# A change to a kernel

A Trainium2 kernel in raw Bass. Each change is traced through the code before it is run; then its result is given, and at the end why.

## The inputs

From the reference program:

~~~python
D_MODEL = 1024
BATCH = 1
SEQ = 512
DEPTH = 2
CHUNK = 64
HGRN_BLOCK = 16
SB_BLOCK = 128
N_EVEN = (DEPTH + 1) // 2
N_ODD = DEPTH // 2
A_HEADS = 4
A_DK = 128
A_DV = 128
A_QK = A_HEADS * A_DK
A_V = A_HEADS * A_DV
B_HEADS = 4
B_HD = 128
B_WIDTH = B_HEADS * B_HD
P_EVEN = 2 * A_QK + 2 * A_V + 3 * B_WIDTH
MIX_EVEN = A_V + B_WIDTH
C_HEADS = 8
C_DQK = 64
C_DV = 128
C_QK = C_HEADS * C_DQK
C_V = C_HEADS * C_DV
C_CONV = 4
P_ODD = 2 * C_QK + 2 * C_V + 2 * C_HEADS
FFN_DIM = 2816
FFN_CONV = 3
EPS = 1e-6
DEPTH_2 = 1
HEAD_DIM = 64
N_HEADS = D_MODEL // HEAD_DIM
N_HEADS_A = N_HEADS // 2
N_HEADS_B = N_HEADS - N_HEADS_A
DILATED_CONFIGS = ((128, 1), (512, 4), (2048, 16))
BLOCK = 128
KV_RANK = D_MODEL // 8
IDX_HEADS = 8
IDX_DIM = 64
IDX_SCALE = (IDX_HEADS * IDX_DIM) ** -0.5
TOPK_MAX = 256
D_FF = -(-8 * D_MODEL // (3 * 256)) * 256
D_IN = sum(SPLITS)
_drawn_inputs = setup_inputs
def setup_inputs(seed=0):
    out = dict(first_inputs(seed))
    for name, value in second_inputs(seed + 1).items():
        if name != "x":
            out[name + "_2"] = value
    return out
def setup_inputs(seed=0):
    import zlib
    import numpy as np
    out = dict(_drawn_inputs(seed))
    spreads = {}
    factors = {'norm_mix_g': 4.187,
     'norm_ffn_g': 4.337,
     'hgrn_norm_g': 7.382,
     'odd_conv_b': 7.48,
     'odd_norm_g': 8.0,
     'ffn_conv_b': 5.152,
     'b_ada_2': 3.361,
     'g_attn_2': 3.771,
     'kv_norm_g_2': 8.0,
     'g_ffn_2': 8.0,
     'g_final_2': 2.791}
    for name, (base, spread) in spreads.items():
        noise = np.random.default_rng([zlib.crc32(name.encode()), seed]).standard_normal(out[name].shape)
        drawn = base * np.exp(spread * noise) if base else spread * noise
        out[name] = jnp.asarray(drawn.astype(out[name].dtype))
    for name, factor in factors.items():
        out[name] = (out[name] * factor).astype(out[name].dtype)
    return out
~~~

## The kernel

This version passes the check below. Parts that the changes do not touch are left out, as marked.

~~~python
from contextlib import ExitStack
import numpy as np
import concourse.bass as bass
from concourse import mybir
F32 = mybir.dt.float32
F32R = mybir.dt.float32r
U8 = mybir.dt.uint8
ALU = mybir.AluOpType
ACT = mybir.ActivationFunctionType
ds = bass.ds
P = 128
D = 1024
# ... lines 13 to 72 left out
PAIR = 40
EARLY_HEADS = 5
# ... lines 75 to 128 left out
def build(nc, x_in, wstream, adastream, c_in, ccol_in, cols_in, const_in, mask_in, gatew_in, wuk_in, wuv_in, out):
    with ExitStack() as ctx:
# ... lines 131 to 196 left out
        with ExitStack() as r:
# ... lines 198 to 210 left out
            GROWS = sb("o_gm", [PAIR, T], F32, r)
            GM = GROWS[0:8, :]
# ... lines 213 to 221 left out
            with ExitStack() as gates:
                GMR = sb("o_gm_hilo", [PAIR, T], F32R, gates)
                GIR = sb("o_gi_hilo", [PAIR, T], F32R, gates)
# ... lines 225 to 284 left out
        S = {}
        def sig(name):
            if name not in S:
                S[name] = sem(name)
            return S[name]
# ... lines 290 to 377 left out
        def _(pe):
# ... lines 379 to 738 left out
            for j in range(NTB):
                mm = pe.transpose(M[0][:, 8 * j:8 * j + 8], GA[:, j * P:(j + 1) * P], const("ident")[0:8, 0:8])
            mm.then_inc(sig("gate_cols"), 1)
            def output_gate(c):
                n = N0["odd_in"] + 16 + c
                pe.wait_ge(w_split, n + 1)
                if c:
                    pe.wait_ge(sig("og_out"), c)
                for k in range(KT):
                    mm = three(M[3][:], whi[n % SPL][:, k * P:(k + 1) * P], wlo[n % SPL][:, k * P:(k + 1) * P],
                               Hhi[:, k, :], Hlo[:, k, :], k == 0, k == KT - 1)
                mm.then_inc(pe_done, 1)
            def mmaxima(h):
                if h >= 2:
                    pe.wait_ge(sig("mw"), 2 * (h // 2))
                pe.matmul(M[1 + h % 2][:], SELR[:, h * P:(h + 1) * P], GMR[:], start=True, stop=True).then_inc(sig("mbc"), 1)
            def mscores(g):
                pe.wait_ge(sig("mexpo"), 2 * g + 2)
                if g == 0:
                    for u in range(4):
                        pe.wait_ge(gfree[u], G0["odd_out"][u])
                    pe.wait_ge(sig("qk_silu"), 8)
                else:
                    pe.wait_ge(sig("mw"), 2 * g)
                for a, i in HEAD_ORDER:
                    rows = slice(64 * a, 64 * a + 64)
                    b, o = HEAD_BANK[a][i]
                    if (a, i) == (1, 2):
                        pe.wait_ge(sig("pair_half"), g + 1)
                    mm = pe.matmul(HB[b][:, o:o + T - P * i], QK[rows, 4 + g, i * P:(i + 1) * P], QK[rows, g, i * P:T],
                                   start=True, stop=True)
                    if (a, i) == (0, 2):
                        mm.then_inc(sig("pair_half"), 1)
                    if i == 3:
                        mm.then_inc(sig(f"pair_mm{a}"), 1)
            def head_row(h):
                return SELC[:, 8 * h:8 * h + 8]
            def mvalues(h):
                pe.wait_ge(sig("mw"), h + 1)
                if h == 0:
                    pe.wait_ge(sig("floor_copied"), 1)
                else:
                    pe.wait_ge(sig("mnum"), h)
                w = OW[:, h % 2, :]
                for i in range(NTB):
                    mm = pe.matmul(G[3][:, i * P:T], OV[:, i, h * P:(h + 1) * P], w[:, OFF_I[i]:OFF_I[i] + T - P * i],
                                   start=(i == 0), stop=(i == NTB - 1))
                mm.then_inc(sig("mo"), 1)
            def mdenominator(h):
                pe.matmul(M[0][32:40, :], head_row(h), work[:, 2 + h % 2, :], start=False, stop=True, tile_position=(0, 32),
                          skip_group_check=True).then_inc(sig("mden"), 1)
            def msquares(h):
                pe.matmul(M[0][0:8, :], head_row(h), sqt[:, h % 2, :], start=False, stop=True, tile_position=(0, 0),
                          skip_group_check=True).then_inc(sig("mss"), 1)
            pe.wait_ge(sig("gate_neg"), 1)
            mmaxima(0)
            mmaxima(1)
            pe.wait_ge(sig("gate_scans"), 2)
            pe.wait_ge(gfree[3], G0["odd_out"][3])
            for j in range(NTB):
                mm = pe.transpose(G[3][:, 8 * j:8 * j + 8], GE[:, j * P:(j + 1) * P], const("ident")[0:8, 0:8])
            mm.then_inc(sig("floor_cols"), 1)
            def minv_spread(h):
                if h == 0:
                    pe.wait_ge(sig("minv"), 1)
                    pe.wait_ge(sig("mw"), 8)
                if h == EARLY_HEADS:
                    pe.wait_ge(sig("minv"), 2)
                    pe.wait_ge(sig("og_out"), 8)
                if h in SPREAD_AFTER:
                    pe.wait_ge(sig("mixo"), SPREAD_AFTER[h])
                src = GIR if h < EARLY_HEADS else GMR
                pe.matmul(M[SPREAD_BANK[h]][:], SELR[:, h * P:(h + 1) * P], src[:], start=True, stop=True).then_inc(sig("minv_bc"), 1)
            def turn_sums():
                pe.wait_ge(sig("mabs"), 2)
                for j in range(NTB):
                    mm = pe.transpose(M[0][:, PAIR * j:PAIR * j + PAIR], GROWS[:, j * P:(j + 1) * P], const("ident")[0:PAIR, 0:PAIR])
                mm.then_inc(sig("msum_cols"), 1)
            def turn_inverses():
                pe.wait_ge(sig("minv_cols"), 1)
# ... lines 819 to 827 stand in the diff
            pe.wait_ge(sig("gate_am"), 1)
            def msums(h):
                if h == 0:
                    pe.wait_ge(sig("msums_zero"), 1)
# ... lines 832 to 839 stand in the diff
            for g in range(4):
                output_gate(2 * g)
# ... lines 842 to 860 stand in the diff
                tile_chunk(N0["odd_out"] + u, (N0["odd_out"] + u) % SPL, u, G0["odd_out"][u])
            for u in range(4):
                tile_chunk(4 + N0["odd_out"] + u, (N0["odd_out"] + u) % SPL, u, 1 + G0["odd_out"][u])
            norm(3)
            tiles("ffn1", 11)
            down("down1", 1)
            norm(4)
            first_tiles("idx_in", FILL["idx_in"])
            bc[0] += 1
            bcast(M[1], bc[0])
            for c in range(2, 6):
                tile_chunk(N0["idx_in"] + c, (N0["idx_in"] + c) % SPL, c % 4, G0["idx_in"][c % 4] + c // 4)
            def index_logits(g):
                if g == 0:
                    pe.wait_ge(sig("x_normed"), KT)
                    pe.wait_ge(gfree[0], G0["attn_in"][0])
                    pe.wait_ge(gfree[3], G0["attn_in"][3])
                else:
                    pe.wait_ge(sig("ix_relu"), 2 * g)
                for a, j in SCORE_ORDER:
                    rows = slice(64 * a, 64 * a + 64)
                    b, o = PAIR_J[a][j]
                    if (a, j) == (1, 1):
                        pe.wait_ge(sig("pair_half"), HEAD_PAIRS + g + 1)
                    mm = pe.matmul(SB5[b][:, o:o + P * (j + 1)], T2[rows, g, j * P:(j + 1) * P], T2[rows, 4, 0:P * (j + 1)],
                                   start=True, stop=True)
                    if (a, j) == (0, 1):
                        mm.then_inc(sig("pair_half"), 1)
                    if j == 0:
                        mm.then_inc(sig(f"pair_mm{a}"), 1)
            def attn_tile(c):
                u = ATTN_BANK[c]
                tile_chunk(N0["attn_in"] + c, (N0["attn_in"] + c) % SPL, u, G0["attn_in"][u] + ATTN_BANK[:c].count(u))
            index_logits(0)
            for j in range(NTB):
                mm = pe.transpose(G[2][:, 8 * j:8 * j + 8], wirow[:, j * P:(j + 1) * P], const("ident")[0:8, 0:8])
            mm.then_inc(sig("wi_t"), 1)
            attn_tile(0)
            index_logits(1)
            attn_tile(1)
            index_logits(2)
            pe.wait_ge(sig("wi_ready"), 1)
            attn_tile(2)
            index_logits(3)
            attn_tile(3)
            pe.wait_ge(sig("ckv_sq"), 1)
            pe.wait_ge(sig("ix_relu"), 8)
            for j in range(NTB):
                mm = pe.matmul(normps[:, j:j + 1], sqt[:, 0, j * P:(j + 1) * P], const("ones")[:, 0:1], start=True, stop=True)
            mm.then_inc(norm_sum, 1)
            attn_tile(4)
            bc[0] += 1
            bcast(rstdps, bc[0])
            for c in range(5, 8):
                attn_tile(c)
            pe.wait_ge(sig("ckv_n"), 1)
            for u in range(4):
                pe.matmul(M[u][:], wuk[:, u, :], T2[:, 5, :], start=True, stop=True).then_inc(sig("kb_mm"), 1)
            for j in range(NTB):
                pe.wait_ge(sig("kb_copied"), j + 1)
                pe.matmul(M[j][:], T2[:, 5, j * P:(j + 1) * P], wuv[:], start=True, stop=True).then_inc(sig("vb_mm"), 1)
            token_body(N0["attn_in"] + 8, N0["attn_in"] + 8, [g + 2 for g in G0["attn_in"]])
            def scores(p, part):
                if p == 0:
                    pe.wait_ge(sig("vb_copied"), 4)
                else:
                    if p == 4:
                        pe.wait_ge(gfree[1], G0["attn_out"][1])
                    pe.wait_ge(sig("att_z"), 2 * p)
                q0, k0 = (10, 14) if p < 4 else (6, 0)
                for a, j in part:
                    rows = slice(64 * a, 64 * a + 64)
                    b, o = PAIR_J[a][j]
                    if (a, j) == (1, 1):
                        pe.wait_ge(sig("att_half"), p + 1)
                    if p == 0 and b == 4:
                        pe.wait_ge(gfree[3], G0["attn_out"][3])
                    mm = pe.matmul(SB5[b][:, o:o + P * (j + 1)], T2[rows, q0 + p % 4, j * P:(j + 1) * P],
                                   T2[rows, k0 + p % 4, 0:P * (j + 1)], start=True, stop=True)
                    if (a, j) == (0, 1):
# ... lines 941 to 1015 left out
        def _(dve):
# ... lines 1017 to 1146 left out
                    ins = dve.tensor_tensor(PP[h % 2][:, o], PP[h % 2][:, o], const("after"), ALU.mult)
# ... lines 1148 to 1336 left out
            link(dve.memset(GM, 1.0))
            link(dve.tensor_tensor_scan(GB[:], GM, GF[:], 0.0, ALU.mult, ALU.add))
            dve.tensor_tensor(GA[:], GI[:], GB[:], ALU.subtract).then_inc(sig("gate_scans"), 1)
            dve.wait_ge(sig("gate_scans"), 1)
            link(dve.tensor_tensor_scan(GM, GA[:], GA[:], 0.0, ALU.max, ALU.max))
            dve.tensor_tensor(GE[:], GM, GB[:], ALU.add).then_inc(sig("gate_m"), 1)
            dve.wait_ge(sig("gate_m"), 1)
            link(dve.tensor_scalar(GM, GM, -1.0, None, ALU.mult))
            def pair_rows(pair, rows):
                link(dve.memset(pair[:].bitcast(F32), 0.0))
                link(dve.tensor_copy(pair[0:8, :], rows))
                return dve.tensor_tensor(pair[32:PAIR, :], rows, pair[0:8, :].bitcast(F32), ALU.subtract)
            pair_rows(GMR, GM).then_inc(sig("gate_neg"), 1)
            dve.wait_ge(sig("gate_cols"), 1)
            dve.tensor_copy(am[:, :], M[0][:, 0:32]).then_inc(sig("gate_am"), 1)
            dve.wait_ge(sig("gate_am"), 1)
            dve.memset(M[0][0:40, :], 0.0).then_inc(sig("msums_zero"), 1)
            def mexponents(h):
                dve.wait_ge(sig("mbc"), h + 1)
                for i in range(NTB):
                    n = T - P * i
                    ins = dve.tensor_scalar(OE[:, h % 2, OFF_I[i]:OFF_I[i] + n], M[1 + h % 2][:, i * P:T], am[:, 8 * i + h:8 * i + h + 1], 0.0,
                                            ALU.add, ALU.min)
                ins.then_inc(sig("mexpo"), 1)
            def mweights(h):
                dve.wait_ge(sig(f"pair_mm{h % 2}"), h // 2 + 1)
                dve.wait_ge(sig("mexp"), h + 1)
                if h >= 2:
                    dve.wait_ge(sig("mden"), h - 1)
                w = OW[:, h % 2, :]
                for i in range(NTB):
                    b, o = HEAD_BANK[h % 2][i]
                    n = T - P * i
                    dve.scalar_tensor_tensor(out=w[:, OFF_I[i]:OFF_I[i] + n], in0=HB[b][:, o:o + n], scalar=0.125,
                                             in1=OE[:, h % 2, OFF_I[i]:OFF_I[i] + n], op0=ALU.mult, op1=ALU.mult).then_inc(sig("mwraw"), 1)
                dve.wait_ge(sig("mwraw"), 4 * h + 4)
                for i in range(NTB):
                    ins = dve.copy_predicated(w[:, OFF_I[i]:OFF_I[i] + P], masks[:, 10, :], const("zero"))
                ins.then_inc(sig("mw"), 1)
            def mweight_sum(h):
                dve.wait_ge(sig("mw"), h + 1)
                w, total = OW[:, h % 2, :], work[:, 2 + h % 2, :]
                dve.tensor_copy(total[:, 0:P], w[:, OFF_I[0]:OFF_I[0] + P])
                link(dve.tensor_tensor(total[:, P:T], w[:, OFF_I[0] + P:OFF_I[0] + T], w[:, OFF_I[1]:OFF_I[1] + T - P], ALU.add))
                link(dve.tensor_tensor(total[:, 2 * P:T], total[:, 2 * P:T], w[:, OFF_I[2]:OFF_I[2] + T - 2 * P], ALU.add))
                dve.tensor_tensor(total[:, 3 * P:T], total[:, 3 * P:T], w[:, OFF_I[3]:OFF_I[3] + P], ALU.add).then_inc(sig("mwsum"), 1)
            def gated(h):
                dve.wait_ge(sig("mnum"), h + 1)
                dve.wait_ge(sig("og_out"), h + 1)
                dve.scalar_tensor_tensor(out=NUM[:, h, :], in0=NUM[:, h, :], scalar=col("onorm_g", h), in1=OG[:, h, :],
                                         op0=ALU.mult, op1=ALU.mult).then_inc(sig("my"), 1)
            def pair_copy(pair, rows, n):
                link(dve.tensor_copy(pair[0:n, :], rows))
                dve.tensor_tensor(pair[32:32 + n, :], rows, pair[0:n, :].bitcast(F32), ALU.subtract).then_inc(sig("minv"), 1)
            def early_variances():
                n = EARLY_HEADS
                dve.wait_ge(sig("mabs"), 1)
                link(dve.tensor_tensor(GB[0:n, :], GB[0:n, :], GE[0:n, :], ALU.max))
                link(dve.scalar_tensor_tensor(out=GB[0:n, :], in0=GB[0:n, :], scalar=EPS * P, in1=GB[0:n, :], op0=ALU.mult, op1=ALU.mult))
                dve.tensor_tensor(GB[0:n, :], GB[0:n, :], GA[0:n, :], ALU.add).then_inc(sig("mvar"), 1)
                link(dve.memset(GIR[:].bitcast(F32), 0.0))
                dve.wait_ge(sig("mrms"), 1)
                link(dve.reciprocal(GM[0:n, :], GA[0:n, :]))
            def last_variances():
                dve.wait_ge(sig("msum_cols"), 1)
                sums = M[0][:, 0:NTB * PAIR].rearrange("p (j r) -> p j r", r=PAIR)
                low = floor[:].rearrange("p (j r) -> p j r", r=8)
                link(dve.tensor_tensor(low, sums[:, :, 32:PAIR], low, ALU.max))
                link(dve.scalar_tensor_tensor(out=floor[:], in0=floor[:], scalar=EPS * P, in1=floor[:], op0=ALU.mult, op1=ALU.mult))
                dve.tensor_tensor(low, sums[:, :, 0:8], low, ALU.add).then_inc(sig("mvar"), 1)
                dve.wait_ge(sig("mrms"), 2)
                dve.reciprocal(rms[:], rst[:]).then_inc(sig("minv_cols"), 1)
                dve.wait_ge(sig("minv_rows"), 1)
                pair_copy(GMR, M[0][0:8, :], 8)
            def normed_head(h):
                dve.wait_ge(sig("minv_bc"), h + 1)
                dve.wait_ge(sig("my"), h + 1)
                dve.tensor_tensor(NUM[:, h, :], NUM[:, h, :], M[SPREAD_BANK[h]][:], ALU.mult).then_inc(sig("mixo"), 1)
            def split_head(h):
                dve.wait_ge(hhi_ready, KT * 4 + h + 1)
                dve.tensor_tensor(Hlo[:, h, :], NUM[:, h, :], Hhi[:, h, :].bitcast(F32), ALU.subtract).then_inc(h_ready, 1)
            mexponents(0)
# ... lines 1419 to 1443 stand in the diff
            normed_head(4)
            gated(7)
            split_head(4)
            last_variances()
            for h in range(EARLY_HEADS, 8):
                normed_head(h)
                split_head(h)
            clear_squares()
            residual_tiles("odd_out", 3, 64)
            norm(3, 5, col("norm_ffn_g", 8, 8), (72, 80))
            ffn("ffn1", 1, COL["fconv_w"] + 66, 25, 21, C2, 11)
            down("down1", 4, 88, gain=True)
            norm(7, 6, col("g_attn", 0, 8), (96, 104), first_gain=col("final_g", 0, 8))
            normed_x(4, col("final_g", 0, 8), bank=M[1], done=True)
            dve.wait_ge(small_loaded, 96)
            def seg(j, n=None):
                return slice(OFF_J[j], OFF_J[j] + (P * (j + 1) if n is None else n))
            dve.wait_ge(sig("wi_ready"), 1)
            for h in range(8):
                dve.wait_ge(sig("ix_relu"), h + 1)
                if h >= 1:
                    dve.wait_ge(sig("vector_parts"), h)
                for j in range(NTB):
                    w = wi[:, 8 * j + h:8 * j + h + 1]
                    if h == 0:
                        ins = dve.tensor_scalar(SC[:, seg(j)], Z[h % 2][:, seg(j)], w, None, ALU.mult)
                    else:
                        ins = dve.scalar_tensor_tensor(out=SC[:, seg(j)], in0=Z[h % 2][:, seg(j)], scalar=w, in1=SC[:, seg(j)],
                                                       op0=ALU.mult, op1=ALU.add)
                ins.then_inc(sig("vector_parts"), 1)
            dve.wait_ge(sig("vector_parts"), 8)
            rms_n[0] += 1
            ready(inverse_rms(4, rms_n[0]))
            for j in range(NTB):
                o = OFF_J[j] + P * j
                ins = dve.copy_predicated(SC[:, o:o + P], masks[:, 8, :], const("neg"))
            link(ins)
            def largest(rounds):
                with dve.Fori(0, rounds) as i:
                    link.inside(i, 2)
                    for j in range(1, NTB):
                        ins = dve.max(top8[:, 8 * j - 8:8 * j], SC[:, seg(j)])
                    link(ins)
                    dve.tensor_copy(rms[:, 31:32], cols[:, 0:1])
                    for j in range(1, NTB):
                        ins = dve.match_replace(SC[:, seg(j)], top8[:, 8 * j - 8:8 * j], SC[:, seg(j)], TAKEN)
                    link(ins)
                link.left(rounds, 2)
            largest(EARLY_ROUNDS)
            spread()
            link(dve.tensor_tensor(T2[:, 5, :], T2[:, 5, :], rstdps[:], ALU.mult))
            dve.tensor_scalar(T2[:, 5, :], T2[:, 5, :], col("kv_g"), None, ALU.mult).then_inc(sig("ckv_n"), 1)
            largest(MID_ROUNDS)
            def excluded():
                dve.tensor_scalar(SC[:, seg(0)], SC[:, seg(0)], 0.5 * NEG, NEG, ALU.is_lt, ALU.mult)
                for j in range(1, NTB):
                    ins = dve.tensor_scalar(SC[:, seg(j)], SC[:, seg(j)], 0.5 * TAKEN, NEG, ALU.is_gt, ALU.mult)
                link(ins)
            def bias(g):
                if g < 8:
                    dve.scalar_tensor_tensor(out=BI[:, g % 4, 0:T], in0=DL[:, 0:T], scalar=-SLOPE_A[g], in1=DL[:, T:2 * T],
                                             op0=ALU.mult, op1=ALU.add).then_inc(sig("att_b"), 1)
                else:
                    for j in range(NTB):
                        ins = dve.scalar_tensor_tensor(out=BI[:, g % 4, seg(j)], in0=DL[:, 384 - P * j:T], scalar=-SLOPE_B[g - 8],
                                                       in1=SC[:, seg(j)], op0=ALU.mult, op1=ALU.add)
                    ins.then_inc(sig("att_b"), 1)
            def logits(g):
                q = 4 * (g % 4)
                dve.wait_ge(sig("att_s1"), 2 * (g // 2) + 1)
                dve.wait_ge(sig("att_b"), g + 1)
                if g >= 4:
                    dve.wait_ge(sig("att_t"), 6 * (g // 2 - 2) + (5 if g % 2 else 3))
                for j in (3, 1, 2, 0):
                    if j == 2 and g % 2 == 0:
                        dve.wait_ge(sig("att_s0"), g // 2 + 1)
                    elif j == 2:
                        dve.wait_ge(sig("att_s1"), 2 * (g // 2) + 2)
                    b, o = PAIR_J[g % 2][j]
                    bi = BI[:, g % 4, 384 - P * j:T] if g < 8 else BI[:, g % 4, seg(j)]
# ... lines 1524 to 1590 left out
        def _(act):
# ... lines 1592 to 1795 left out
                        else:
                            act.activation(y, G[2 * jj][:], ACT.Silu).then_inc(z_ready, 1)
                            act.wait_ge(z_ready, j + FT * f + 1)
                            act.activation(rms[:, 30 + jj:31 + jj], y[:, 0:1], ACT.Copy).then_inc(gfree[2 * jj], 1)
                        act.wait_ge(gfree[2 * jj + 1], i + G0[phase][2 * jj + 1] + 1)
                        act.activation(Phi[:, ds(j, 1), :].rearrange("p a t -> p (a t)"), work[:, 2 + jj, :], ACT.Copy).then_inc(phi_ready, 1)
            ffn("ffn0", 0, COL["fconv_w"], COL["fconv_b"])
            squares(2, "down0")
            act.wait_ge(pe_done, N0["odd_in"])
            act.dma_start(gw_f[:], gatew_in).then_inc(small_loaded, 16)
            act.dma_start(SEL, const_in[0:PAIR, CST["sel"]:CST["sel"] + 1024]).then_inc(small_loaded, 16)
            act.dma_start(SELC[:], const_in[:, CST["selcol"]:CST["selcol"] + 64]).then_inc(small_loaded, 16)
            norm(2, 3, 48, ACT.Silu)
            with act.Fori(0, 2) as i:
                for u in range(4):
                    c = 4 * i + u
                    y = QK[:, ds(c, 1), :].rearrange("p a t -> p (a t)")
                    act.wait_ge(pe_done, c + N0["odd_in"] + 1)
                    act.activation(y, G[u][:], ACT.Identity, bias=cols[:, ds(c + COL["oconv_b"], 1)],
                                   scale=cols[:, ds(c + COL["oconv_w"] + 24, 1)]).then_inc(sig("oy"), 1)
            for u in range(4):
                act.wait_ge(gfree[u], G0["odd_in"][u] + 2)
            for c in range(8):
                act.activation(QK[:, c, :], QK[:, c, :], ACT.Silu).then_inc(sig("qk_silu"), 1)
            act.wait_ge(sig("gate_mm"), 1)
            act.activation(GI[:], M[2][0:8, :], ACT.Identity, bias=cols[0:8, COL["gate_b"]:COL["gate_b"] + 1])
            act.activation(GF[:], M[2][32:40, :], ACT.Copy).then_inc(sig("gate_copied"), 1)
            act.wait_ge(sig("gate_bias"), 1)
            act.preload_act_table_set("natural_log_exp_and_others")
            link(act.activation(GE[:], GF[:], ACT.Abs))
            link(act.activation(GE[:], GE[:], ACT.Exp, scale=-1.0))
            act.activation(GE[:], GE[:], ACT.Ln, bias=1.0).then_inc(sig("gate_soft"), 1)
            act.wait_ge(sig("gate_m"), 1)
            act.activation(GE[:], GE[:], ACT.Exp, scale=-1.0).then_inc(sig("gate_scans"), 1)
            for i in range(2):
                for j in range(4):
                    if j < 3:
                        act.wait_ge(sig("token_banks"), 6 + 3 * i + j + 1)
                    else:
                        act.wait_ge(pe_done, 4 * i + N0["odd_in"] + 12)
                    act.activation(OV[:, j, 512 * i:512 * i + 512], G[j][:], ACT.Copy).then_inc(gfree[j], 1)
            def decays(h):
                act.wait_ge(sig("mexpo"), h + 1)
                act.activation(OE[:, h % 2, :], OE[:, h % 2, :], ACT.Exp).then_inc(sig("mexp"), 1)
            def numerators(h):
                act.wait_ge(sig("mo"), h + 1)
                if h >= 2:
                    act.wait_ge(sig("mss"), h - 1)
                act.activation(sqt[:, h % 2, :], G[3][:], ACT.Square).then_inc(sig("msq"), 1)
                act.activation(NUM[:, h, :], G[3][:], ACT.Copy).then_inc(sig("mnum"), 1)
            def gate_out(c):
                act.wait_ge(pe_done, N0["odd_in"] + 16 + c + 1)
                act.activation(OG[:, c, :], M[3][:], ACT.Sigmoid).then_inc(sig("og_out"), 1)
            def early_sums():
                act.wait_ge(sig("mss"), EARLY_HEADS)
                act.wait_ge(sig("mden"), EARLY_HEADS + 1)
                act.activation(GA[:], M[0][0:8, :], ACT.Copy)
                act.activation(GB[:], M[0][32:40, :], ACT.Abs).then_inc(sig("mabs"), 1)
            def last_sums():
                act.wait_ge(sig("mss"), 8)
                act.wait_ge(sig("minv"), 1)
                act.activation(GROWS[:], M[0][0:PAIR, :], ACT.Abs).then_inc(sig("mabs"), 1)
            def early_roots():
                act.wait_ge(sig("mvar"), 1)
                act.activation(GA[0:EARLY_HEADS, :], GB[0:EARLY_HEADS, :], ACT.Sqrt, scale=1.0 / P).then_inc(sig("mrms"), 1)
            def last_roots():
                act.wait_ge(sig("mvar"), 2)
                act.activation(rst[:], floor[:], ACT.Sqrt, scale=1.0 / P).then_inc(sig("mrms"), 1)
            def head_high(h):
                act.wait_ge(sig("mixo"), h + 1)
                act.activation(Hhi[:, h, :], NUM[:, h, :], ACT.Copy).then_inc(hhi_ready, 1)
            act.wait_ge(sig("floor_cols"), 1)
            act.activation(floor[:], G[3][:, 0:32], ACT.Copy).then_inc(sig("floor_copied"), 1)
            decays(0)
            decays(1)
            for g in range(4):
                gate_out(2 * g)
                gate_out(2 * g + 1)
                if g == 3:
                    act.preload_act_table(ACT.Sqrt)
# ... lines 1876 to 1884 stand in the diff
                if g < 3:
# ... lines 1886 to 1893 stand in the diff
            for h in range(EARLY_HEADS, 8):
                head_high(h)
            squares(3, "odd_out")
            norm(3, 5, 72, ACT.Gelu_apprx_tanh)
            ffn("ffn1", 1, COL["fconv_w"] + 66, COL["fconv_b"] + 22)
            squares(4, "down1", double_gain)
            act.wait_ge(pe_done, N0["idx_in"])
            act.dma_start(DL[:], const_in[:, CST["dist"]:CST["dist"] + 1024]).then_inc(small_loaded, 16)
            act.dma_start(wuk[:], wuk_in).then_inc(small_loaded, 16)
            act.dma_start(wuv[:], wuv_in).then_inc(small_loaded, 16)
            act.wait_ge(sig("eps_sq_set"), 1)
            roots(8, eps_sq)
            act.activation(sqt[:, 1, :], X[:, KT - 1, :], ACT.Square).then_inc(sq_ready, 1)
            high_tiles(96)
            roots(0, col("eps"))
            for c in range(6):
                act.wait_ge(pe_done, N0["idx_in"] + c + 1)
                if c == 5:
                    link(act.activation(sqt[:, 0, :], G[1][:], ACT.Square))
                if c == 4:
                    act.activation(T2[0:64, 4, :], G[0][0:64, :], ACT.Copy)
                    act.activation(T2[64:128, 4, :], G[0][0:64, :], ACT.Copy)
                    act.activation(wirow, G[0][64:72, :], ACT.Copy, scale=IDX_SCALE).then_inc(gfree[0], 1)
                else:
                    act.activation(T2[:, c, :], G[c % 4][:], ACT.Copy).then_inc(gfree[c % 4], 1)
            act.activation(rms[:, 30:31], cols[:, 0:1], ACT.Copy).then_inc(sig("ckv_sq"), 1)
            act.wait_ge(sig("wi_t"), 1)
            act.activation(wi[:], G[2][:, 0:32], ACT.Copy).then_inc(sig("wi_ready"), 1)
            def evict(chunk, bank, tile, scale=1.0):
                act.wait_ge(pe_done, N0["attn_in"] + chunk + 1)
                act.activation(T2[:, tile, :], G[bank][:], ACT.Copy, scale=scale).then_inc(gfree[bank], 1)
            for g in range(4):
                for a in range(2):
                    act.wait_ge(sig(f"pair_mm{a}"), HEAD_PAIRS + g + 1)
                    h = 2 * g + a
                    if h >= 2:
                        act.wait_ge(sig("vector_parts"), h - 1)
                    act.activation(Z[a][:, 0:512], SB5[3 * a][:], ACT.Relu)
                    act.activation(Z[a][:, 512:1024], SB5[1 + 3 * a][:], ACT.Relu)
                    act.activation(Z[a][:, 1024:TRI], M[2][:, 256 * a:256 * a + 256], ACT.Relu).then_inc(sig("ix_relu"), 1)
                evict(g, ATTN_BANK[g], 10 + g, 0.125)
            nrm[0] += 1
            act.wait_ge(norm_sum, nrm[0])
            act.activation(rms[:, 0:4], normps[:, 0:4], ACT.Sqrt, bias=col("eps"), scale=1.0 / P).then_inc(rms_ready, 1)
            for u in range(4):
                evict(4 + u, ATTN_BANK[4 + u], 14 + u)
            for u in range(4):
                act.wait_ge(sig("kb_mm"), u + 1)
                act.activation(T2[:, u, :], M[u][:], ACT.Copy).then_inc(sig("kb_copied"), 1)
            for j in range(NTB):
                act.wait_ge(sig("vb_mm"), j + 1)
                act.activation(VB[:, j, :], M[j][:], ACT.Copy).then_inc(sig("vb_copied"), 1)
            for j in range(4):
                if j < 3:
                    act.wait_ge(sig("token_banks"), 12 + j + 1)
                else:
                    act.wait_ge(pe_done, N0["attn_in"] + 12)
                act.activation(VA[:, j, :], G[j][:], ACT.Copy).then_inc(gfree[j], 1)
            def exps(g):
                act.wait_ge(sig("att_m"), g + 1)
                for j in range(NTB):
                    o = slice(OFF_J[j], OFF_J[j] + P * (j + 1))
                    q = 4 * (g % 4) + j
                    ins = act.activation(Z[g % 4][:, o], Z[g % 4][:, o], ACT.Exp, bias=nmx[:, q:q + 1], accum_out=sm[:, q:q + 1])
                ins.then_inc(sig("att_e"), 1)
            def copy_turned(p, pieces):
                if p >= 1 and 0 in pieces:
                    act.wait_ge(sig("att_o0"), p)
                    act.wait_ge(sig("att_o1"), p)
                for c in pieces:
                    if (p, c) in VECTOR_PIECES:
                        continue
                    act.wait_ge(sig("att_t"), 6 * p + c + 1)
                    if c in (0, 1, 3, 4):
                        dst = PS[:, c // 3, 512 * (c % 3):512 * (c % 3) + 512]
                        ins = act.activation(dst, G[c % 2][:], ACT.Copy)
                    elif c == 2:
                        ins = act.activation(PS[:, :, 1024:TRI], G[0][:].rearrange("p (a t) -> p a t", a=2), ACT.Copy)
                    else:
                        act.wait_ge(sig("att_i0"), p + 1)
# ... lines 1974 to 2066 left out
~~~

## The check

Each version is built for the chip and then run in the instruction-level simulator with its race detector on. The run must end, and the outputs must be finite and agree with the reference within bounds. A version can fail by a data race, a semaphore race, a deadlock, NaN or inf, wrong values, a read of memory that it has not written, or a refusal by the build. The simulator fills memory that was never written with NaN and refuses most reads of bytes that still belong to an earlier tile. The race detector takes semaphore waits and drains, with what follows from them, as order. Queue order serves between TensorE's matmuls and transposes, except in the row-tile case below; on another engine it does not order a compute instruction's write after an earlier compute instruction's read, whatever the distance. It also counts as data races, when nothing orders them, two engines on one PSUM bank and 32-partition quadrant, reads included; two matmuls from different row tiles of one tiling mode into one bank and quadrant; and two Pool instructions in which different Q7 cores both read or both write the same 16 partitions, the cores being counted from each operand's start partition. A wait on an engine's compute instruction covers its earlier compute instructions. Most reads of SBUF or PSUM bytes last written under another tensor's name are refused, padding included.

## Change 1, to the kernel above

~~~diff
--- before.py
+++ after.py
@@ -819,9 +819,6 @@
                 for j in range(NTB):
                     mm = pe.transpose(M[0][0:8, j * P:(j + 1) * P], rms[:, 8 * j:8 * j + 8], const("ident"))
                 mm.then_inc(sig("minv_rows"), 1)
-            def last_squares():
-                pe.wait_ge(sig("msq"), 8)
-                msquares(7)
             def last_spreads():
                 for h in range(EARLY_HEADS, 8):
                     minv_spread(h)
@@ -832,8 +829,6 @@
                 else:
                     pe.wait_ge(sig("msq"), h)
                 pe.wait_ge(sig("mwsum"), h + 1)
-                if h == EARLY_HEADS + 1:
-                    pe.wait_ge(sig("mabs"), 1)
                 if h >= 1:
                     msquares(h - 1)
                 mdenominator(h)
@@ -842,19 +837,31 @@
                 mscores(g)
                 output_gate(2 * g + 1)
                 mvalues(2 * g)
-                msums(2 * g)
-                for h in (2 * g + 2, 2 * g + 3):
-                    if h < 8:
-                        mmaxima(h)
-                    else:
-                        minv_spread(h - 8)
-                mvalues(2 * g + 1)
-                if g == 3:
-                    minv_spread(2)
-                    minv_spread(3)
-                msums(2 * g + 1)
-            minv_spread(4)
+                if g < 3:
+                    msums(2 * g)
+                    mmaxima(2 * g + 2)
+                    mmaxima(2 * g + 3)
+                    mvalues(2 * g + 1)
+                    msums(2 * g + 1)
+            pe.wait_ge(sig("msq"), 6)
+            pe.wait_ge(sig("mabs"), 1)
+            msquares(5)
+            mvalues(7)
+            minv_spread(0)
+            minv_spread(1)
+            pe.wait_ge(sig("mwsum"), 7)
+            pe.wait_ge(sig("msq"), 7)
+            msquares(6)
+            mdenominator(6)
+            minv_spread(2)
+            minv_spread(3)
             pe.wait_ge(sig("mnum"), 8)
+            def last_squares():
+                minv_spread(4)
+                pe.wait_ge(sig("mwsum"), 8)
+                pe.wait_ge(sig("msq"), 8)
+                msquares(7)
+                mdenominator(7)
             first_tiles("odd_out", FILL["odd_out"], count=WIDE_OUT,
                         before={1: last_squares, 2: turn_sums, 3: turn_inverses, 4: last_spreads})
             for u in range(WIDE_OUT, 4):
@@ -1419,25 +1426,26 @@
             mexponents(1)
             for g in range(4):
                 mweights(2 * g)
-                mweight_sum(2 * g)
+                if g < 3:
+                    mweight_sum(2 * g)
                 mweights(2 * g + 1)
-                if g == 3:
-                    pair_copy(GIR, GM[0:EARLY_HEADS, :], EARLY_HEADS)
-                mweight_sum(2 * g + 1)
-                if g == 3:
-                    gated(6)
-                else:
+                if g < 3:
+                    mweight_sum(2 * g + 1)
                     mexponents(2 * g + 2)
                     gated(2 * g)
                     mexponents(2 * g + 3)
                     gated(2 * g + 1)
                 if g == 2:
                     early_variances()
+            pair_copy(GIR, GM[0:EARLY_HEADS, :], EARLY_HEADS)
+            mweight_sum(6)
             normed_head(0)
             normed_head(1)
             split_head(0)
+            mweight_sum(7)
             split_head(1)
             normed_head(2)
+            gated(6)
             normed_head(3)
             split_head(2)
             split_head(3)
@@ -1876,9 +1884,6 @@
                 numerators(2 * g)
                 if g < 3:
                     decays(2 * g + 2)
-                else:
-                    head_high(0)
-                    head_high(1)
                 numerators(2 * g + 1)
                 if g == 2:
                     early_sums()
@@ -1886,8 +1891,8 @@
                     decays(2 * g + 3)
                 if g == 2:
                     early_roots()
-            head_high(2)
-            head_high(3)
+            for h in range(4):
+                head_high(h)
             last_sums()
             head_high(4)
             last_roots()
~~~

### Trace

1. Hunks in the diff's order.
- PE, old `last_squares` removed: waits `msq` 8, then `msquares(7)` into M[0][0:8].
- PE, `msums`: the wait `mabs` 1 at h == 6 is removed.
- PE, main loop and tail: `msums(2 * g)`, `mmaxima`, `mvalues(2 * g + 1)` and `msums(2 * g + 1)` now run only for g < 3. For heads 5, 6 and 7 the tail writes out squares, denominators and spreads 0 to 3. The new `last_squares` holds spread 4, `msquares(7)` and `mdenominator(7)`. Touched: M[0] rows 0:8 and 32:40, G[3], the spread banks, `mss`, `mden`, `mo`, `minv_bc`.
- DVE: `pair_copy(GIR, ...)` moves out of the loop, `mweight_sum(6)` and `mweight_sum(7)` move after it, and `gated(6)` moves after `normed_head(2)`. Touched: work[:, 2:4], `mwsum`, `minv`, `my`.
- ACT: `head_high(0)` and `head_high(1)` move behind `numerators(7)`, and a loop covers heads 0 to 3. Touched: Hhi, `hhi_ready`.

2. Removed `mabs` wait. It kept PE from adding to M[0] while `early_sums` read it. Trips g = 0..2 run `msums(0)` to `msums(5)`, which issue squares 0..4 and denominators 0..5. `early_sums` waits `mss` 5 and `mden` 6, and both are reached by `msums(5)`. The next write to M[0] is `msquares(5)` in the tail, behind `pe.wait_ge(sig("mabs"), 1)`. The increment sits on the second ACT copy, and a wait on it covers the first copy. The protection is kept.

3. Can the tail deadlock at heads 6 and 7? `mvalues(6)` needs `mw` 7 and `mnum` 6. `mweights(6)` needs `mden` 5 and `mweights(7)` needs `mden` 6, both reached by `msums(5)`. `numerators(6)` needs `mo` 7 and `mss` 5, and raises `msq` and `mnum` to 7. `numerators(7)` needs `mss` 6, from `msquares(5)`, and `mo` 8, from `mvalues(7)`. The tail issues those two in that order. `msquares(5)` needs only `msq` 6, and `mvalues(7)` needs `mnum` 7. No cycle is found there.

4. DVE order against PE. Spread 0 waits `minv` 1, given by `pair_copy` right after `mweights(7)`, and `mw` 8. `mwsum` 7 comes from `mweight_sum(6)`, which stands before `normed_head(0)`. `mweight_sum(7)` follows `split_head(0)`. That split needs `hhi_ready` from `head_high(0)`, which follows `numerators(7)` on ACT, and `numerators(7)` needs `mo` 8 and `mss` 6, both issued before spread 0. The bodies of `first_tiles`, `SPREAD_BANK` and `SPREAD_AFTER` are left out. On the printed waits, normed heads 0 to 3 themselves wait for spreads 0 to 3 and `my` up to 4, and nothing shown closes a cycle with `last_squares`.

5. Buffers of the delayed sums. `mweight_sum(6)` overwrites work[:, 2], last read by `mdenominator(4)`; `mweights(6)` already waited `mden` 5. `mweight_sum(7)` overwrites work[:, 3], read by `mdenominator(5)`; `mweights(7)` waited `mden` 6. Their source OW slots 0 and 1 get no later `mweights`. `sqt` slot 1 is rewritten by `numerators(7)` behind `mss` 6, after `msquares(5)` read it. All of these are ordered.

6. `gated(6)` later: `my` still rises in the order 0..7. `normed_head(3)` needs 4, and six are already counted. `normed_head(4)` needs 5. No count shifts.

7. Who orders the last read of M[0]? The reader is unchanged:
`act.wait_ge(sig("mss"), 8)`
`act.wait_ge(sig("minv"), 1)`
`act.activation(GROWS[:], M[0][0:PAIR, :], ACT.Abs)`
PAIR is 40, so the read covers rows 0:8 (squares) and also rows 32:40 (denominators). No wait names `mden`. In the old order `msums(7)` issued `mdenominator(7)`, and `msquares(7)` came later in `last_squares`. So `mss` 8 came from an instruction after the eighth denominator and covered it.

8. In the new order `last_squares` ends with
`msquares(7)`
`mdenominator(7)`
The `mss` count: squares 0..4 in the loop give 5, square 5 gives 6, square 6 gives 7, square 7 gives 8. At that point `mden` stands at 7, because `mdenominator(7)` is issued after the matmul that raises `mss` to 8. The Trainium skill's tensor engine page says matmuls start and end in program order, so `mss` 8 proves everything before `msquares(7)` done and nothing after it. `mdenominator(7)` writes M[0][32:40, :] with no order against the ACT read of those rows.

9. Does another ACT wait cover it? ACT before `last_sums` has `head_high(0..3)`, waiting `mixo` up to 4. Those come from normed heads 0 to 3, which need `minv_bc` up to 4, from spreads issued before `last_squares`. `minv` 1 is from `pair_copy`, earlier still. `hhi_ready` is ACT's own output. Nothing ACT waits on before `last_sums` descends from `mdenominator(7)`.

10. Does the reverse order hold, PE waiting for the read? `mabs` 2 is awaited only in `turn_sums`, at the next `before` key, after `last_squares`. `mdenominator(7)` is preceded by `mwsum` 8 and `msq` 8 only. Neither direction is closed. Both sides touch the same bank and the quadrant 32 to 63, so it is a byte overlap and also the bank conflict that the Trainium skill's PSUM page names between TensorE and ScalarE. Depending on timing head 7's denominator could also lack its sum, but the missing order exists on any schedule.

11. Remaining places. The final transposes into M[0] wait `mabs` 2. `mdenominator(6)` precedes `mss` 8 and is covered. G[3] for `mvalues(7)` waits `mnum` 7, so `numerators(6)` has read it. No new operand kind appears.

12. Weighing: the printed lines show no deadlock and no wrong count. The swap of `msquares(7)` and `mdenominator(7)` removes the order that `last_sums` relied on, and the race is certain because it depends on no timing. The forecast is a data race on M[0] rows 32:40 between PE and ACT.

Verdict before the run: it fails with a data race (chance of passing: 4 in 100).

### Result

The version failed with a data race.

~~~text
PsumBankConflict: PSUM bank conflict (core 0): Activation READ(mix0) and the earlier PE WRITE(mix0) both use PSUM bank 4, partitions 32-63, and nothing orders them: the earlier instruction is PE instruction #3575 and engine Activation is only synchronized with PE instructions through #3574.
Prior Instruction I-3583 :  PE Matmult out=[dt.float32@mix0_set+16384:[[512, 8], [1, 512]]] in=[dt.float32@work_set+1536:[[2048, 128], [1, 512]], dt.float32@o_selcol_set+56:[[64, 128], [1, 8]]] start_tensor_calc=False stop_tensor_calc=True tile_size=(128, 32) tile_position=(0, 32)  update:S[mden]++1
Current Instruction I-9186 : ACT Activation wait:S[minv]>=1 out=[dt.float32@o_gm_set:[[512, 40], [1, 512]]] in=[dt.float32@mix0_set:[[512, 40], [1, 512]], 0, 1, 0] func=ActivationFunctionType.Abs  update:S[mabs]++1
~~~

## Trying a fix

Step 8 found this fault: PE #3575 (I-3583) is `mdenominator(7)`, and `mss` 8 orders the ACT read I-9186 only through #3574, `msquares(7)`. Issuing the denominator first restores that cover; `early_sums` already waits `mden`.

~~~diff
--- before.py
+++ after.py
@@ -861,6 +861,6 @@
                 pe.wait_ge(sig("mwsum"), 8)
                 pe.wait_ge(sig("msq"), 8)
+                mdenominator(7)
                 msquares(7)
-                mdenominator(7)
             first_tiles("odd_out", FILL["odd_out"], count=WIDE_OUT,
                         before={1: last_squares, 2: turn_sums, 3: turn_inverses, 4: last_spreads})
~~~

With the swap, the matmul that raises `mss` to 8 follows `mdenominator(7)`, so the existing wait in `last_sums` covers both row groups. Both waits, `mwsum` 8 and `msq` 8, still precede the pair, and no count changes. The remaining risk is a second fault behind `last_sums`, in `last_variances` or the left-out `first_tiles`; the printed waits show none, so a pass is likely. Chance of passing: 90 in 100.

The patched version passed the check.

The run confirms the patch in the simulator only, as the patched version was not run on a chip. The patch cures the fault: the eighth denominator again precedes the matmul that raises `mss` to 8, with no added wait. It gives up only the order of two matmuls inside `last_squares`; the rest of the change stays. A wait for `mden` 8 in `last_sums` would order the same read (not run).

## Why change 1 failed

By the Trainium skill's tensor engine page, matmuls complete in program order, so a wait on one of them covers those issued before it and none behind it. Before the change, `msums(7)` issued `mdenominator(7)` ahead of `msquares(7)`, so the one wait on `mss` in `last_sums` served both sums.

A chip would be open to harm (not run). The PSUM page says that a TensorE write and a ScalarE read in one bank and quadrant at the same time raise `PSUM_COLLISION` and can return wrong data. The copy may also miss head 7's sum.

The trace in hindsight. Step 8 decided it, with step 7 (the read reaches rows 32:40) and steps 9 and 10 closing both directions.

Three side statements are wrong. Step 1 says "For heads 5, 6 and 7 the tail writes out squares, denominators": only denominators 6 and 7 leave the loop, since `msums(5)` there still issues denominator 5, as step 2 counts. Step 3 says "`msquares(5)` needs only `msq` 6": the tail also puts `pe.wait_ge(sig("mabs"), 1)` in front of it, as step 2 says; `early_sums` gives that after `msums(5)`, so no deadlock follows. Step 10 says "`mdenominator(7)` is preceded by `mwsum` 8 and `msq` 8 only": PE also waits for `mnum` 8 in front of `first_tiles`, but `numerators(7)` gives that ahead of the ACT read, so the race stands.

Step 4 rested partly on left-out `first_tiles`, `SPREAD_BANK` and `SPREAD_AFTER`. The patched version's pass settles its deadlock doubt in the simulator.

To carry over. When instructions of one compute engine are reordered, check each instruction elsewhere that waits on only one of their semaphores: its wait covers those issued up to that increment, so any other that it depends on must stay in front of it or be waited for as well.
